# A change to a kernel

A Trainium2 kernel in Tile. Each change is traced through the code before it is run; then its result is given, and at the end why.

## The inputs

From the reference program:

~~~python
D_MODEL = 1024
BATCH = 1
SEQ = 1024
DEPTH = 1
FOX_HEADS = 8
FOX_HEAD_DIM = 64
FOX_WIDTH = FOX_HEADS * FOX_HEAD_DIM
Q_BLOCK = 128
FORGET_BIAS_INIT = 5.0
GMLP_GROUPS = 8
GMLP_GROUP_DIM = 64
GMLP_WIDTH = GMLP_GROUPS * GMLP_GROUP_DIM
GMLP_CHUNK = 128
N_EXPERTS = 32
TOP_K = 4
D_FF = D_MODEL
SWIGLU_LIMIT = 7.0
SWIGLU_ALPHA = 1.702
MOE_BLOCK = 128
PLE_DIM = 256
LN_EPS = 1e-5
DEEPNORM_ALPHA = (2.0 * DEPTH) ** 0.25
DEEPNORM_BETA = (8.0 * DEPTH) ** -0.25
OFF_Q = 0
OFF_K = OFF_Q + FOX_WIDTH
OFF_V = OFF_K + FOX_WIDTH
OFF_F = OFF_V + FOX_WIDTH
OFF_U = OFF_F + FOX_HEADS
OFF_GV = OFF_U + GMLP_WIDTH
OFF_GA = OFF_GV + GMLP_WIDTH
OFF_GB = OFF_GA + D_MODEL
D_IN_PROJ = OFF_GB + D_MODEL
SPLIT_POINTS = (OFF_K, OFF_V, OFF_F, OFF_U, OFF_GV, OFF_GA, OFF_GB)
kernel_name = 'hybrid_fox_gmlp_moe_block'
_first_inputs = setup_inputs
_narrow_inputs = setup_inputs
~~~

The reference program's inputs, by name, type and shape:

~~~text
x: float32 [1, 1024, 1024]
p: float32 [1, 1, 1024, 256]
w_in: float32 [1, 1024, 4616]
b_in: float32 [1, 4616]
gmlp_ln_g: float32 [1, 512]
gmlp_ln_b: float32 [1, 512]
w_spatial: float32 [1, 8, 128, 128]
b_spatial: float32 [1, 8, 128]
w_branch_a: float32 [1, 512, 1024]
w_branch_b: float32 [1, 512, 1024]
w_out: float32 [1, 1024, 1024]
b_out: float32 [1, 1024]
ln1_g: float32 [1, 1024]
ln1_b: float32 [1, 1024]
w_router: float32 [1, 1024, 32]
b_router: float32 [1, 32]
w_gate_up: float32 [1, 32, 1024, 2048]
b_gate_up: float32 [1, 32, 2048]
w_down: float32 [1, 32, 1024, 1024]
b_down: float32 [1, 32, 1024]
ln2_g: float32 [1, 1024]
ln2_b: float32 [1, 1024]
w_ple: float32 [1, 256, 1024]
w_ple_gate: float32 [1, 1024, 1024]
b_ple_gate: float32 [1, 1024]
ln3_g: float32 [1, 1024]
ln3_b: float32 [1, 1024]
~~~

## The kernel

This version passes the check below. Parts that the changes do not touch are left out, as marked.

~~~python
import math
from contextlib import ExitStack
import concourse.bass as bass
import concourse.tile as tile
from concourse import mybir
from concourse.bass import ds
from concourse._compat import with_exitstack
FT = mybir.dt.float32
F16 = mybir.dt.float16
BF = mybir.dt.bfloat16
I32 = mybir.dt.int32
U32 = mybir.dt.uint32
AF = mybir.ActivationFunctionType
OP = mybir.AluOpType
AX = mybir.AxisListType
ET = mybir.EngineType
P = 128
T = 1024
D = 1024
NB = T // P
KB = D // P
E = 32
H = 8
WS = 256.0
# ... lines 25 to 27 left out
OFF_V, OFF_U, OFF_GV, OFF_GA, OFF_GB = 1024, 1544, 2056, 2568, 3592
PICK_TILES, PICK = 4, 26
WIN = [120, 256, 232, 208, 192, 180, 176, 168, 164, 160, 156, 150, 144, 138, 134, 130, 128,
       128, 128, 126, 126, 126, 120, 120, 120, 112, 104, 104, 104, 98, 96, 90]
ORDER = [0, 30, 2, 27, 29, 5, 24, 31, 1, 28, 17, 4, 23, 16, 11, 10, 21, 12, 8, 20, 14, 3, 25, 18, 6, 19, 13, 7, 22, 15, 9, 26]
FULL = [0, 24, 27]
N_T8, N_T4, N_T2 = 15, 16, 4
class Pipe:
    def __init__(self):
        self.n, self.q = 0, {}
    def at(self, delay, f, *args):
        self.q.setdefault(self.n + delay, []).append((f, args))
    def first(self, delay, f, *args):
        self.q.setdefault(self.n + delay, []).insert(0, (f, args))
    def tick(self):
        self.n += 1
        for f, args in self.q.pop(self.n, []):
            f(*args)
# ... lines 46 to 48 left out
class K:
# ... lines 50 to 57 left out
    def t4(self, shape, dtype, name):
        return self.arena.tile(shape, dtype, tag="t4", name=name, bufs=N_T4)
# ... lines 60 to 66 left out
        self.nc.gpsimd.dma_start(t, bass.AP(tensor=src.tensor, offset=src.offset, ap=[[0, P], [1, t.shape[-1]]]))
    def split(self, hi, lo, src, scale):
        nc = self.nc
        nc.scalar.activation(hi, src, AF.Copy, scale=scale)
        nc.vector.scalar_tensor_tensor(lo, src, scale, hi, op0=OP.mult, op1=OP.subtract)
    def stage(self, parts, cols=256, st=None):
        st = st or (self.t4 if cols <= 128 else self.t8)([P, KB, cols], FT, "stage")
# ... lines 74 to 76 left out
    def unit(self, st, cols=256, u=None):
# ... lines 78 to 80 left out
    def stage_half(self, src, kh, st=None):
        st = st or self.t8([P, KB // 2, 512], FT, "stage")
# ... lines 83 to 87 left out
        self.nc.vector.tensor_scalar(b, v.bitcast(I32), 1, None, op0=OP.logical_shift_right)
# ... lines 89 to 121 left out
def consts(k):
# ... lines 123 to 125 left out
    nc.gpsimd.affine_select(out=k.identf, in_=k.identf, compare_op=OP.not_equal, fill=1.0, base=0,
                            pattern=[[-1, P]], channel_multiplier=1)
# ... lines 128 to 131 left out
    nc.gpsimd.affine_select(out=k.tri, in_=k.tri, compare_op=OP.is_ge, fill=0.0, base=0,
                            pattern=[[1, P]], channel_multiplier=-1)
    k.trilm = k.t2([P, P], FT, "trilm")
    nc.gpsimd.memset(k.trilm, 1.0)
    nc.gpsimd.affine_select(out=k.trilm, in_=k.trilm, compare_op=OP.is_ge, fill=0.0, base=0,
                            pattern=[[-1, P]], channel_multiplier=1)
# ... lines 138 to 143 left out
    nc.gpsimd.affine_select(out=k.causal, in_=k.causal, compare_op=OP.is_ge, fill=-1e30, base=0,
                            pattern=[[-1, P]], channel_multiplier=1)
def w_in_unit(k, c0, cols=256):
# ... lines 147 to 169 left out
def pre(k, p):
# ... lines 171 to 188 left out
    def v_stage(s):
        c0 = OFF_V + 260 * s
# ... lines 191 to 193 left out
    st = [v_stage(0)]
# ... lines 195 to 201 left out
    rows = k.t2([32, P], FT, "rows")
# ... lines 203 to 243 left out
    st = []
# ... lines 245 to 282 left out
    def c1():
# ... lines 284 to 313 left out
    def qk_group(c, which, half):
        sl = slice(half * 512, half * 512 + 512)
        bias = bqk[:, 4 * which + c:4 * which + c + 1]
        def fin(ps):
# ... lines 318 to 323 left out
            for h in range(2):
                hs = slice(64 * h, 64 * h + 64)
                for r in range(2):
                    rs = slice(64 * r, 64 * r + 64)
# ... lines 328 to 466 left out
        st, u = parts[-1]
# ... lines 468 to 478 left out
    for c in range(4):
        for j in range(NB):
            items += [(2 * c, NB - 1 - j), (2 * c + 1, j)]
        last.add(items[-1])
# ... lines 483 to 485 left out
    for n, it in enumerate(items):
# ... lines 487 to 492 left out
        if r % 2 == 0 and 2 <= r < 10 and c < 3:
            u = unit_by(st.pop(0) if r == 2 else None, r // 2 - 1)
        if r == 9 and c < 2:
            units["qk", c + 2] = u
            if c == 0:
                st.append(qk_stage(3))
            else:
                st.append(w_in_unit(k, OFF_GA))
# ... lines 501 to 509 left out
        q.tick()
        p.tick()
        a_qk(*it, q)
        for _ in range(2 if r < 3 else 1):
            if fill:
                fill.pop(0)()
    mT = [[k.t8([P, 4, T], F16, "mT") for _ in range(2)] for _ in range(2)]
    wa, wb = a["w_branch_a"][0], a["w_branch_b"][0]
    def branch_stage(j):
        c0 = P * j
        out = []
        if j >= 2:
            out.append(w_in_unit(k, OFF_GA + c0, P))
        out.append(w_in_unit(k, OFF_GB + c0, P))
        out.append(k.stage([(slice(4 * n, 4 * n + 4), w[:, c0:c0 + P].rearrange("(k p) c -> p k c", p=P))
                            for n, w in enumerate((wa, wb))], P))
        return out
    def merge(j, half, tgs, pss):
        for n in range(2):
            nc.vector.scalar_tensor_tensor(tgs[n], tgs[n], 1.0, pss[n], op0=OP.add, op1=OP.mult)
        nc.vector.scalar_tensor_tensor(tgs[0], tgs[0], 1.0 / 16, tgs[1], op0=OP.mult, op1=OP.add)
# ... lines 531 to 534 left out
    def w_out(n):
        uo.append(k.unit(wo.pop(n)))
# ... lines 537 to 539 left out
    us = {0: [k.unit(s, P) for s in sts.pop(0)]}
    sts[1] = branch_stage(1)
    tgs = {}
    def gates(j, half):
        if j < 2:
            tgs[j, half] = [tga[j, half], k.t4([P, 512], FT, "tg")]
        else:
            t = k.t4([P, 2, 512], FT, "tg")
# ... lines 548 to 550 left out
            p.tick()
            q.tick()
        for g in gate_group(us[j][-2], 0, j, 1, half, tgs[j, half][1]):
            g()
    def branches(j, half):
        sl = slice(half * 512, half * 512 + 512)
        pss = []
        for src, b0 in ((aT, 0), (sT, 4)):
            pss.append(k.bank())
            three(nc, pss[-1], 4, lambda b: pair(us[j][-1])(b0 + b), lambda b: (src[0][:, b, sl], src[1][:, b, sl]))
        p.at(1, merge, j, half, tgs.pop((j, half)), pss)
    for j in range(KB + 1):
        for half in range(2):
            p.tick()
            q.tick()
            if j < KB:
                gates(j, half)
            if half == 0:
                if j + 1 < KB:
                    us[j + 1] = [k.unit(s, P) for s in sts.pop(j + 1)]
# ... lines 571 to 576 left out
            p.tick()
            q.tick()
# ... lines 579 to 582 left out
        us.pop(j - 1, None)
    p.tick()
    return mT, uo
GS = 2.0 ** 14
AS = 16.0 * GS
def row_halves(k, src, name):
    nc = k.nc
    t = k.t2([P, D], F16, name)
    r = k.t4([1, D], FT, "brow")
# ... lines 592 to 601 left out
def mid(k, mT, uo, windows, p):
    tc, nc, a = k.tc, k.nc, k.a
    c = k.const
    k.h1d = tc.dram_tile([T + 2 * P, D], FT, name="h1_dram")
    k.acc = tc.dram_tile([T + 2 * P, D], FT, name="acc_dram")
    bout, fill_bout = row_halves(k, a["b_out"], "bout")
    fill_bout()
    g1, b1 = (k.t4([P, D], FT, n) for n in ("g1", "b1"))
# ... lines 610 to 615 left out
    bd = k.t4([96, D], FT, "bd")
    for n in range(3):
        nc.gpsimd.dma_start(bd[32 * n:32 * n + 32], a["b_down"][0])
    bds = k.t4([96, D], F16, "bds")
    nc.scalar.activation(bds, bd, AF.Copy, scale=16.0)
    nc.vector.scalar_tensor_tensor(bds[64:96], bd[64:96], 16.0, bds[64:96], op0=OP.mult, op1=OP.subtract)
    iota = k.iota = c.tile([P, E], FT, name="iota")
    nc.gpsimd.iota(iota, pattern=[[1, E]], base=0, channel_multiplier=0, allow_small_or_imprecise_dtypes=True)
    iotap = k.iotap = c.tile([P, 1], FT, name="iotap")
    nc.gpsimd.iota(iotap, pattern=[[0, 1]], base=0, channel_multiplier=1, allow_small_or_imprecise_dtypes=True)
    k.iota1 = c.tile([P, 256], F16, name="iota1")
    nc.gpsimd.iota(k.iota1, pattern=[[1, 256]], base=1, channel_multiplier=0, allow_small_or_imprecise_dtypes=True)
    k.dummy = c.tile([P, 2], FT, name="dummy")
    for n in range(2):
        nc.vector.tensor_scalar(k.dummy[:, n:n + 1], iotap, float(T + P * n), None, op0=OP.add)
# ... lines 631 to 633 left out
    nc.gpsimd.affine_select(out=tris, in_=ones, compare_op=OP.is_gt, fill=0.0, base=0,
                            pattern=[[1, P]], channel_multiplier=-1)
    qrank = c.tile([E, E], FT, name="qrank")
    for q, (r, _) in enumerate(windows):
        nc.gpsimd.memset(qrank[:, q:q + 1], float(r))
    k.bias = c.tile([P, 16, E], FT, name="bias")
    half = lambda n, m: k.bias[:, n, :m // 2].bitcast(F16)
    keysub, kcsub, eq, diag = k.bias[:E, 0], k.bias[:E, 2, 0:1], k.bias[:E, 2, 1:2], half(1, E)[:E]
    mr1, place1, e1, g1c, e1g = half(6, NB), k.bias[:, 5, :NB], k.bias[:, 8], k.bias[:, 9, :NB], k.bias[:, 10]
    val1 = half(4, 4 * NB).rearrange("p (b v) -> p b v", v=4)
    k.first = k.bias[0:1, 7, 0:1].bitcast(I32)
    tok = c.tile([P, NB], FT, name="tok")
    nc.gpsimd.iota(tok, pattern=[[P, NB]], base=0, channel_multiplier=1, allow_small_or_imprecise_dtypes=True)
    k.val = c.tile([P, NB, 4, E], F16, name="val")
    nc.vector.tensor_copy(k.val[:, :, 0], tok[:, :, None].to_broadcast([P, NB, E]))
    nc.vector.memset(k.val[:, :, 1], 1.0)
    nc.vector.tensor_copy(val1[:, :, 0], tok)
    nc.vector.memset(val1[:, :, 1], 1.0)
    key, kcol, cnt = c.tile([E, E], FT, name="key"), c.tile([E, 2], FT, name="kcol"), c.tile([E, 2], FT, name="cnt")
    rank = c.tile([E, 1], FT, name="rank")
    zero = k.t4([P, D], FT, "zero")
    nc.gpsimd.memset(zero, 0.0)
    for n in range(2):
        nc.gpsimd.dma_start(k.h1d[T + n * P:T + n * P + P, :], zero)
        nc.gpsimd.dma_start(k.acc[T + n * P:T + n * P + P, :], zero)
    W0 = windows[0][1]
    oh1 = k.t4([P, NB, W0], FT, "oh1")
# ... lines 661 to 663 left out
    def load(i):
        h1[i] = k.t4([P, D], FT, "h1")
        nc.sync.dma_start(h1[i], a["x"][0, i * P:(i + 1) * P, :])
    def mix(i, n2):
# ... lines 668 to 678 left out
        def fin():
            nc.vector.scalar_tensor_tensor(x, x, ALPHA * 4.0 * WS, ps, op0=OP.mult, op1=OP.add)
            if n2 and i + 1 < NB:
                k.norm(h1[i], D, g1, b1, EPS * (4.0 * WS) ** 2)
                nc.sync.dma_start(k.h1d[i * P:(i + 1) * P, :], h1[i])
                if i < NB - 2:
                    p.at(2, lambda: turned.append(turn(i)) or i < NB - 3 and p.at(1, lambda: logits(i, turned.pop(0))))
# ... lines 686 to 689 left out
    def last(n2, fin):
        x = h1[NB - 1]
        if not n2:
            end.append(k.small([P, 2, 6], FT, "bn_s"))
        fin()
        nc.vector.bn_stats(end[0][:, n2], x[:, n2 * 512:n2 * 512 + 512])
        if n2:
            k.norm(x, D, g1, b1, EPS * (4.0 * WS) ** 2, end[0], 2)
            nc.sync.dma_start(k.h1d[(NB - 1) * P:NB * P, :], x)
    end, turned = [], []
    def turn(i):
        t = k.t4([P, KB, P], FT, "h1T")
# ... lines 702 to 719 left out
    def choose(i, ps):
        lo = k.small([P, E], FT, "lo", 1)
        nc.vector.tensor_tensor(lo, ps[:, :E], br, op=OP.add)
        k.dump(f"lo{i}", lo)
        top, idx = k.small([P, 8], FT, "top"), k.small([P, 8], U32, "idx")
        nc.vector.max(top, lo)
        nc.vector.max_index(idx, top, lo)
        g4, idf, w = k.small([P, 4], FT, "g4"), k.small([P, 4], FT, "idf"), k.small([P, 2], FT, "gw")
        nc.vector.tensor_scalar(w[:, 0:1], top[:, 0:1], -1.0, None, op0=OP.mult)
        nc.scalar.activation(g4, top[:, 0:4], AF.Exp, bias=w[:, 0:1], accum_out=w[:, 1:2])
        nc.vector.tensor_copy(idf, idx[:, 0:4])
        eq = k.small([P, 4, E], FT, "eq", 1)
        nc.vector.tensor_tensor(eq, iota[:, None, :].to_broadcast([P, 4, E]),
                                idf[:, :, None].to_broadcast([P, 4, E]), op=OP.is_equal)
        nc.vector.reciprocal(w[:, 1:2], w[:, 1:2])
        nc.vector.tensor_scalar(g4, g4, w[:, 1:2], None, op0=OP.mult)
        nc.vector.tensor_tensor(eq, eq, g4[:, :, None].to_broadcast([P, 4, E]), op=OP.mult)
        nc.vector.tensor_reduce(out=G[:, i], in_=eq.rearrange("p f e -> p e f"), axis=AX.X, op=OP.add)
        if i == PICK_TILES - 1:
            gm1.append(chosen(PICK_TILES))
        if i < NB - 3:
            p.at(1, gates, i)
    def chosen(n):
        gm = k.small([P, NB, E], F16, "gm", 1)
        nc.vector.tensor_scalar(gm[:, :n], G[:, :n], 0.0, None, op0=OP.is_gt)
        return gm
    gm1 = []
    def gates(i):
# ... lines 748 to 750 left out
        def fin():
            nc.scalar.activation(gst[0:32, sl], pg[:E, :P], AF.Copy, scale=GS)
            nc.scalar.activation(gst[64:96, sl], pg[:E, :P], AF.Copy, scale=GS)
            nc.vector.scalar_tensor_tensor(gst[32:64, sl], pg[:E, :P], GS, gst[0:32, sl], op0=OP.mult, op1=OP.subtract)
        p.at(1, fin)
        p.at(2, starts.append, lambda: start(i))
    def start(i):
        assert i not in spreads
        t = h1.pop(i)
        for h in range(2):
# ... lines 761 to 763 left out
            p.at(1, nc.vector.scalar_tensor_tensor, t[:, sl], t[:, sl], ALPHA * AS, ps, OP.mult, OP.add)
# ... lines 765 to 772 left out
    def ranks(pcn, ksub, csub):
        nc.vector.scalar_tensor_tensor(key, pcn[:E, :E], 32.0, ksub, op0=OP.mult, op1=OP.subtract)
        nc.vector.scalar_tensor_tensor(kcol[:, 0:1], pcn[:E, E:E + 1], 32.0, csub, op0=OP.mult, op1=OP.subtract)
        nc.vector.tensor_scalar(key, key, kcol[:, 0:1], None, op0=OP.is_gt, op1=OP.add, accum_out=rank)
    def pick1(pcn):
        ranks(pcn, iota[:E], iotap[:E])
        nc.vector.tensor_scalar(eq, rank, float(PICK), None, op0=OP.is_equal)
        nc.vector.tensor_scalar(diag, k.identf[:E, :E], eq, None, op0=OP.mult)
        pk = k.bank()
        nc.tensor.matmul(pk[:1, 64:65], iotap[:E], eq, start=True, stop=True)
# ... lines 783 to 785 left out
        nc.vector.scalar_tensor_tensor(keysub, pk[:E, :E], -65536.0, iota[:E], op0=OP.mult, op1=OP.add)
        nc.vector.scalar_tensor_tensor(kcsub, eq, -65536.0, iotap[:E], op0=OP.mult, op1=OP.add)
    def member(i0, i1):
        for i in range(i0, i1):
            nc.vector.scalar_tensor_tensor(e1g, G[:, i], 1.0, e1, op0=OP.mult, op1=OP.mult, accum_out=g1c[:, i:i + 1])
        nc.vector.tensor_scalar(mr1[:, i0:i1], g1c[:, i0:i1], 0.0, None, op0=OP.is_gt)
    def places(i0, i1):
# ... lines 793 to 797 left out
        def fin():
            sl = slice(i0, i1)
            nc.vector.scalar_tensor_tensor(place1[:, sl], pf[:, sl], 1.0, mr1[:, sl], op0=OP.add, op1=OP.mult)
            for i in range(i0, i1):
                nc.vector.tensor_scalar(oh1[:, i], k.iota1[:, :W0], place1[:, i:i + 1], None, op0=OP.is_equal)
        return fin
    xps = []
    def spread(i, h):
        if not xps:
            xps.extend(k.bank() for _ in range(2))
# ... lines 808 to 814 left out
    def more(n):
        for _ in range(n):
            spread(*todo.pop(0))
    bgu = k.t8([E, 2, D], FT, "bgu")
# ... lines 819 to 822 left out
    for i in range(NB):
        for n2 in range(2):
            p.tick()
            if (i, n2) == (7, 1):
                ps = logits(NB - 3, turned.pop())
# ... lines 828 to 830 left out
            if (i, n2) == (PICK_TILES + 2, 0):
                pcn = counts(PICK_TILES, gm1.pop())
            if (i, n2) == (PICK_TILES + 2, 1):
                pick1(pcn)
                yield
# ... lines 836 to 839 left out
    def step():
        p.tick()
        if starts:
            starts.pop(0)()
    yield
    choose(NB - 3, ps)
    p.tick()
# ... lines 847 to 851 left out
    p.tick()
# ... lines 853 to 863 left out
    yield
    places(7, 8)()
    yield
# ... lines 867 to 870 left out
    nc.vector.tensor_copy(cnt[:, 1:2], iotap[:E])
    perm, perm2 = c.tile([E, E], FT, name="perm"), c.tile([64, E], F16, name="perm2")
    nc.vector.tensor_scalar(perm, qrank, rank, None, op0=OP.is_equal)
    yield xps, oh1
    po = k.bank()
    nc.tensor.matmul(po[:1, :E], iotap[:E], perm, start=True, stop=True)
    k.order = c.tile([1, E], I32, name="order")
# ... lines 878 to 882 left out
    yield
# ... lines 884 to 886 left out
    p.tick()
    k.split(val1[:, :, 2], val1[:, :, 3], g1c, GS)
    yield lambda b: val1[:, b]
# ... lines 890 to 895 left out
    k.place = c.tile([P, NB, E], FT, name="place")
    mr = k.small([P, NB, E], F16, "gm", 1)
    nc.vector.tensor_scalar(mr, prv, 0.0, None, op0=OP.is_gt)
    k.split(k.val[:, :, 2], k.val[:, :, 3], prv, 1.0)
    def turns():
# ... lines 901 to 906 left out
        nc.vector.scalar_tensor_tensor(k.place, ppv, 1.0, mr, op0=OP.add, op1=OP.mult)
        k.dump("place", k.place)
    def biases(kind, v):
        if (kind, v) == ("g", 0):
            pbs.append(k.bank().rearrange("p (n e) -> p n e", n=16))
# ... lines 912 to 916 left out
    def rest():
        return overflow(k, [w for _, w in windows], ones, tris)
    pbs = []
    yield rest, turns, step, biases
N_OVER = 64
def overflow(k, windows, ones, tris):
    tc, nc, c = k.tc, k.nc, k.const
    wrow = c.tile([1, E], FT, name="wrow")
    for r, w in enumerate(windows):
        nc.gpsimd.memset(wrow[:, r:r + 1], float(w))
    one = c.tile([1, 1], FT, name="one")
    nc.vector.memset(one, 1.0)
    yield
    ps = k.bank()
    nc.tensor.matmul(ps[:E, 0:1], wrow, one, start=True, stop=True)
    yield
    first = c.tile([E, NB], FT, name="first")
    nc.gpsimd.iota(first, pattern=[[P, NB]], base=0, channel_multiplier=0, allow_small_or_imprecise_dtypes=True)
    nc.vector.tensor_scalar(first, first, ps[:E, 0:1], None, op0=OP.add)
    act, num, n16 = c.tile([E, NB], FT, name="act"), c.tile([E, 1], FT, name="num"), c.tile([E, 1], F16, name="n16")
    nc.vector.tensor_scalar(act, first, k.rcnt[:, 0:1], None, op0=OP.is_lt, op1=OP.add, accum_out=num)
    nc.vector.tensor_copy(n16, num)
    yield
    nc.tensor.matmul(ps[:E, 4:5], tris[:E, :E], n16, start=True, stop=True)
    nc.tensor.matmul(ps[:1, 8:9], n16, ones[:E, 0:1], start=True, stop=True)
    yield
    k.n_over = c.tile([1, 1], I32, name="n_over")
    nc.vector.tensor_copy(k.n_over, ps[:1, 8:9])
    num2 = c.tile([E, NB], FT, name="num2")
    nc.vector.tensor_scalar(num2, k.iota1[:E, :NB], ps[:E, 4:5], None, op0=OP.add)
    nc.vector.tensor_tensor(num2, num2, act, op=OP.mult)
    oh = k.t4([E, NB, N_OVER], F16, "ohv")
    nc.vector.tensor_tensor(oh, k.iota1[:E, None, :N_OVER].to_broadcast([E, NB, N_OVER]),
                            num2[:, :, None].to_broadcast([E, NB, N_OVER]), op=OP.is_equal)
    vals = c.tile([E, NB, 4], F16, name="ovals")
    nc.vector.memset(vals, 0.0)
    nc.vector.tensor_copy(vals[:, :, 0], k.rcnt[:, 1:2].to_broadcast([E, NB]))
    nc.vector.tensor_copy(vals[:, :, 1], k.iotap[:E].to_broadcast([E, NB]))
    nc.vector.tensor_copy(vals[:, :, 2], first)
    yield
    po = k.bank()
    for j in range(NB):
        nc.tensor.matmul(po[:N_OVER, :4], oh[:, j], vals[:, j], start=j == 0, stop=j == NB - 1)
    yield
    tf, ti = c.tile([N_OVER, 4], FT, name="otf"), c.tile([N_OVER, 4], I32, name="oti")
    nc.vector.tensor_copy(tf, po[:N_OVER, :4])
    nc.vector.tensor_copy(ti, po[:N_OVER, :4])
    k.over_f = tc.dram_tile([N_OVER, 4], FT, name="over_f_dram")
    k.over_i = tc.dram_tile([N_OVER, 4], I32, name="over_i_dram")
    nc.gpsimd.dma_start(k.over_f, tf)
    nc.gpsimd.dma_start(k.over_i, ti)
YS = WS * 16.0
SIG7 = 1.0 / (1.0 + math.exp(-1.702 * 7.0))
def moe(k, windows, m, p):
# ... lines 971 to 973 left out
    nc.vector.memset(k.gscale[:, 0:1], AS / (GS * YS))
    nc.vector.memset(k.gscale[:, 1:2], AS / GS)
    R = len(windows)
    float32 = {q for q, (r, w) in enumerate(windows) if r in FULL and w <= P}
    full = lambda r: r in float32
    windows = {q: w for q, (_, w) in enumerate(windows)}
    bias_of = lambda r, n: k.bias[:, n, r:r + 1] if r != OVER else k.obias[:, n:n + 1]
    reg = {}
    pipe = Pipe()
# ... lines 983 to 986 left out
    def weights(kind, e, u, st=None):
        c0 = 512 * (u // 2) + (D if kind == "u" else 0)
# ... lines 989 to 996 left out
        if kind == "w":
            w = a["w_ple_gate"][0][:, c0:c0 + 512]
        else:
            w = (wdn if kind == "d" else wgu)[ds(e, 1), :, c0:c0 + 512].rearrange("o k c -> (o k) c")
        return k.stage_half(w, u % 2, st)
    seq = []
    for r in range(R):
        for u in range(2):
            seq += [(x, r, 2 * u + kh) for x in "gu" for kh in range(2)]
            if r > 1 and u == (0 if r == R - 1 else 1):
                seq += [("d", r - 1, n) for n in range(4)]
        if r == 0:
            seq += [("d", 0, n) for n in (0, 2, 1, 3)]
    seq[-6:-6] = [("x", R, 0), ("p", R, 0)]
    seq += [("d", R - 1, n) for n in (0, 2, 1, 3)]
    loads = seq + [("w", R, u) for u in range(4)]
    staged, units, seen = {}, {}, set()
    def stage(n, wait=False):
        if n < len(loads) and n not in seen:
            seen.add(n)
# ... lines 1017 to 1021 left out
            staged[n] = weights(kind, expert(r) if r < R else None, u, st)
    def high(n):
        if n < len(loads):
            if loads[n][0] == "p" or loads[n][0] == "d" and full(loads[n][1]):
                units[loads[n]] = staged.pop(n)
# ... lines 1027 to 1039 left out
    def convert(n):
        high(n)
        low(n)
    def win(r):
        return [(w0, min(P, windows[r] - w0)) for w0 in range(0, windows[r], P)]
    idx, gate, xg, xgT, hT, ys = {}, {}, {}, {}, {}, {}
    def onehot(r, place):
        W = windows[r]
        oh = k.t4([P, NB, 256], F16, "oh")
        for b in range(NB):
            nc.vector.tensor_scalar(oh[:, b, :W], k.iota1[:, :W], place(b), None, op0=OP.is_equal)
        return oh
    def pick(r, oh, val):
        out = []
        for w0, n in win(r):
            ps = k.bank()
            for b in range(NB):
                nc.tensor.matmul(ps[:n, :4], oh[:, b, w0:w0 + n], val(b), start=b == 0, stop=b == NB - 1)
            t = k.small([P, 4], FT, "slot_t", 4)
            nc.vector.tensor_copy(t[:n], ps[:n, :4])
            out.append(t)
        return out
    def gather(r, ts, move=True):
        for (w0, n), t in zip(win(r), ts):
            i, g = k.small([P, 1], I32, "slot_i", 10), k.small([P, 1], FT, "slot_g", 10)
            w = k.small([P, 1], FT, "slot_w")
            dummy = k.dummy[:n, w0 // P:w0 // P + 1]
            nc.vector.scalar_tensor_tensor(w[:n], t[:n, 1:2], dummy, t[:n, 0:1], op0=OP.mult, op1=OP.subtract)
            nc.vector.tensor_tensor(i[:n], dummy, w[:n], op=OP.subtract)
            nc.vector.scalar_tensor_tensor(g[:n], t[:n, 2:3], t[:n, 3:4], k.gscale[:n, full(r):full(r) + 1], op0=OP.add, op1=OP.mult)
            idx[r, w0], gate[r, w0] = i, g
            if not move:
                continue
            x = k.t4([P, D], FT, "xg")
# ... lines 1074 to 1081 stand in the diff
            ts = pick(r, oh, lambda b: k.val[:, b, :, r])
            if soon:
                gather(r, ts)
            else:
                p.at(1, gather, r, ts)
        p.at(1 if soon else 2, second)
    def turn(r, w0, n, h, p):
        if r not in xgT:
            xgT[r] = k.t8([P, 2, KB, 256], F16, "xgT")
        t, x = xgT[r], xg[r, w0]
        pt = k.bank()
        for j in range(4):
            b = 4 * h + j
            nc.tensor.transpose(pt[:, j * P:j * P + n], x[:n, b * P:(b + 1) * P], k.identf[:n, :n])
        src = pt.rearrange("p (j t) -> p j t", j=4)[:, :, :n]
        hi, lo = (t[:, s, 4 * h:4 * h + 4, w0:w0 + n] for s in range(2))
        def fin():
            nc.scalar.activation(hi, src, AF.Copy, scale=16.0)
# ... lines 1100 to 1102 left out
    def chunks(kind, r, u):
        if u % 2 == 0:
            n = 4 if windows[r] <= P else 2
            sums[kind, r, u // 2] = [k.bank([P, n, 512 // n]) for _ in range(4 // n)]
        return sums[kind, r, u // 2] if u % 2 == 0 else sums.pop((kind, r, u // 2))
    def columns(r, u, un, x, banks):
        W, n = windows[r], 4 // len(banks)
# ... lines 1110 to 1118 left out
    def s1(kind, r, u, p):
        un = units.pop((kind, r, u))
# ... lines 1121 to 1125 left out
    def take(kind, r, v, banks, p):
        W, n = windows[r], 4 // len(banks)
        if kind == "g":
            zs[r] = [k.t4([P, 4, 256], FT, "z") for _ in range(2)]
# ... lines 1130 to 1135 left out
        z = zs.pop(r)
        if v == 0:
            hT[r] = k.t8([P, KB, 256], FT, "hT") if full(r) else k.t8([P, 2, KB, 256], F16, "hT")
        for i in range(2):
            p.at(i + 1, glu, r, 2 * v + i, z[i][:, :, :W], p)
    def glu(r, u, z, p):
        W = windows[r]
        g, up = z[:, 0:2], z[:, 2:4]
        s = (k.osig if r == OVER else k.t2([P, 2, 256], FT, "sig"))[:, :, :W]
        h = hT[r][:, 2 * u:2 * u + 2, :W] if full(r) else up
        nc.scalar.activation(s, g, AF.Sigmoid, scale=1.702)
        nc.vector.tensor_scalar(up, up, 8.0, -6.0, op0=OP.min, op1=OP.max)
        nc.vector.scalar_tensor_tensor(up, g, 7.0, up, op0=OP.min, op1=OP.mult)
        p.at(1, lambda: nc.vector.scalar_tensor_tensor(h, s, SIG7, up, op0=OP.min, op1=OP.mult))
        if not full(r):
# ... lines 1151 to 1154 left out
    spacer = k.const.tile([1, 1], FT, name="spacer")
    def put(r, w0, n, half, ps):
        if (r, w0) not in ys:
            ys[r, w0] = k.t4([P, D], FT, "y")
        y = ys[r, w0]
        sl = slice(half * 512, half * 512 + 512)
        nc.scalar.activation(y[:n, sl], ps[:n], AF.Copy, scale=gate[r, w0][:n])
        if half:
            nc.gpsimd.memset(spacer, 0.0)
            st = nc.gpsimd.indirect_dma_start(
                out=k.acc, out_offset=bass.IndirectOffsetOnAxis(ap=idx[r, w0][:n, :1], axis=0),
                in_=y[:n], in_offset=None, compute_op=OP.add)
            if w0:
                tc.declare_no_dep(st.ins, sc[-1].ins, reason="other tokens of the same expert")
            sc.append(st)
            del ys[r, w0]
    def s2(r, u, p):
        W = windows[r]
        un, h = units.pop(("d", r, u)), hT[r]
# ... lines 1174 to 1176 left out
        if W <= P:
            if kh == 0:
                yps[r, u // 2] = k.bank()
            ps = yps[r, u // 2] if kh == 0 else yps.pop((r, u // 2))
            o = ps[:W]
            for b in range(4):
                kb, start, stop = 4 * kh + b, kh == 0 and b == 0, kh == 1 and b == 3
                if full(r):
# ... lines 1185 to 1196 left out
        yt = [k.t2([P, 2, 256], FT, "yt") for _ in range(2)]
        def back():
            for w0, n in win(r):
                pt = k.bank()
                for c in range(4):
                    nc.tensor.transpose(pt[:n, c * P:c * P + P], yt[c // 2][:, c % 2, w0:w0 + n], k.identf)
                p.at(1, put, r, w0, n, u // 2, pt)
# ... lines 1204 to 1209 left out
    def ple_turns():
        st = units.pop(("p", R, 0)).rearrange("p a (b c) -> p (a b) c", b=2)
        ple["p"] = k.t8([P, 2, 2, T], F16, "pT")
        for i in range(0, NB, 2):
            pt = k.bank()
            for j in range(4):
                nc.tensor.transpose(pt[:, j * P:(j + 1) * P], st[:, i + j // 2, (j % 2) * P:(j % 2 + 1) * P], k.identf)
            pt = pt.rearrange("p (i k t) -> p k i t", i=2, k=2)
            sl = slice(i * P, (i + 2) * P)
            hi, lo = (ple["p"][:, s, :, sl].rearrange("p k (i t) -> p k i t", i=2) for s in range(2))
            def fin(hi=hi, lo=lo, pt=pt):
                for kk in range(2):
                    k.split(hi[:, kk], lo[:, kk], pt[:, kk], 16.0)
            pipe.at(1, fin)
    def ple_tile(i, h):
        if i % 2 == 0 and h == 0:
            ple[i] = k.t8([P, 2, D], FT, "ple")
            k.pl += [ple[i][:, 0], ple[i][:, 1]]
        ps = k.bank()
        u = units["x", R, 0]
# ... lines 1230 to 1235 stand in the diff
        stage(n)
    next(m)
    for n in range(N_FIRST[0], N_FIRST[1]):
        stage(n)
    for n in range(2):
        high(n)
    next(m)
    low(0, 0)
    next(m)
    low(0, 1)
    (xps, oh1), W = next(m), windows[0]
    xgT[0] = k.t8([P, 2, KB, 256], F16, "xgT")
    for h, pt in enumerate(xps):
        src = pt.rearrange("p (j t) -> p j t", j=4)[:, :, :W]
        if h:
            next(m)
        k.split(*(xgT[0][:, s, 4 * h:4 * h + 4, :W] for s in range(2)), src, 16.0)
    high(2)
    low(1)
    val = next(m)
    oh = k.t4([P, NB, 256], F16, "oh")
    for n in range(3, LEAD):
        high(n)
    nc.scalar.activation(oh[:, :, :W], oh1, AF.Copy)
    for n, (kind, r, u) in enumerate(seq):
        pipe.tick()
        if n + LEAD < len(seq):
            high(n + LEAD)
        if n == 2:
            low(4)
        if n > 1 and n + LEAD - 1 < len(seq):
            low(n + LEAD - 1)
        elif n == 0:
            low(2)
        if n >= 30:
            next(over, None)
        if n == len(seq) - 8:
            fill_bg = post_rows(k)
        if kind == "p":
# ... lines 1275 to 1281 stand in the diff
            if (r, u) == (R - 1, 1):
                convert(len(seq))
            s2(r, u, pipe)
            if r == 0 and u in (1, 3):
                turn(1, 0, windows[1], u // 2, pipe)
        elif kind != "x":
            s1(kind, r, u, pipe)
            if n == 0:
                rest, turns, step, biases = next(m)
            if n == 1:
                biases("g", 0)
                turns()
                find(1, pipe, True)
                gather(0, pick(0, oh, val), False)
                over = rest()
                low(3)
            if n in (3, 5, 7):
                biases(kind, u // 2)
            if n == 4:
                find(2, pipe)
            if r and (kind, u) == ("g", 2):
                find(r + 2, pipe)
            if r and u >= 2 and r + 1 < R:
                i = 2 * (kind == "u") + u - 2
# ... lines 1306 to 1320 stand in the diff
    with tc.For_i(0, n, 1) as it:
        ti, tf = k.small([1, 4], I32, "over_i", 1), k.small([P, 4], FT, "over_f", 1)
        nc.sync.dma_start(ti, k.over_i[ds(it, 1), :])
        nc.sync.dma_start(tf, k.over_f[ds(it, 1), :].to_broadcast([P, 4]))
        e = nc.values_load(ti[0:1, 0:1], engines=[ET.SP], min_val=0, max_val=E - 1)
        sel = k.small([P, E], FT, "over_s", 1)
        nc.vector.tensor_scalar(sel, k.iota, tf[:, 1:2], None, op0=OP.is_equal)
        def choose(out, src, m):
            t = k.t4([P, m, E], FT, "over_p")
            nc.vector.tensor_tensor(t, src, sel[:, None, :].to_broadcast([P, m, E]), op=OP.mult)
            nc.vector.tensor_reduce(out=out, in_=t, axis=AX.X, op=OP.add)
        place, val = k.small([P, NB], FT, "over_pl", 1), k.small([P, NB, 4], F16, "over_v", 1)
        choose(place, k.place, NB)
        nc.vector.tensor_scalar(place, place, tf[:, 2:3], None, op0=OP.subtract)
        nc.vector.tensor_copy(val[:, :, 0:2], k.val[:, :, 0:2, 0])
        for h in range(2, 4):
            half = k.small([P, NB], FT, "over_h", 1)
            choose(half, k.val[:, :, h], NB)
            nc.vector.tensor_copy(val[:, :, h], half)
# ... lines 1340 to 1342 left out
        oh = onehot(OVER, lambda b: place[:, b:b + 1])
        gather(OVER, pick(OVER, oh, lambda b: val[:, b]))
        for h in range(2):
            turn(OVER, 0, P, h, p)
            p.tick()
        k.osig = k.t2([P, 2, 256], FT, "sig")
        st = [k.t8([P, KB // 2, 512], FT, "stage") for _ in range(2)]
        un = [k.t8([P, 2, KB // 2, 512], F16, "unit") for _ in range(2)]
        for m, (kind, u) in enumerate([(x, 2 * v + kh) for v in range(2) for x in "gu" for kh in range(2)]
                                      + [("d", u) for u in range(4)]):
            units[kind, OVER, u] = k.unit(weights(kind, e, u, st[m % 2]), 256, un[m % 2])
            if kind == "d":
                p.drain()
                s2(OVER, u, p)
            else:
                s1(kind, OVER, u, p)
                p.tick()
# ... lines 1360 to 1369 stand in the diff
                pipe.tick()
        pipe.drain()
# ... lines 1372 to 1377 stand in the diff
    k.rows = {}
    for n in ("ln2_g", "ln2_b", "ln3_g", "ln3_b"):
        k.rows[n] = k.t4([P, D], FT, n)
        k.row(k.rows[n], k.a[n][0])
    return fill
def post(k, us, more, p):
    nc, rows = k.nc, k.rows
    h2, hs, pl, zs = {}, {}, k.pl, {}
    def load(i):
        h2[i] = k.t4([P, D], FT, "h2")
        nc.sync.dma_start(h2[i], k.acc[i * P:(i + 1) * P, :])
    su, me, sq, va, y, t = (k.small([P, 2], FT, f"pn{c}", 1) for c in range(6))
    eps, bits = k.small([P, 2], FT, "pn_e", 1), k.small([P, 2], I32, "pn_b", 1)
    halves = k.small([P, 2], FT, "pn_h", 1)
    nc.vector.memset(eps[:, 0:1], EPS * AS * AS)
    nc.vector.memset(eps[:, 1:2], EPS)
    def total(x):
        nc.scalar.activation(k.t2([P, D], F16, "junk"), x, AF.Copy, scale=1.0 / AS, accum_out=su[:, 0:1])
    def means(two, three):
        if two:
            nc.vector.tensor_scalar(me[:, 0:1], su[:, 0:1], -AS / D, None, op0=OP.mult)
        if three:
            nc.vector.tensor_tensor(su[:, 1:2], halves[:, 0:1], halves[:, 1:2], op=OP.add)
            nc.vector.tensor_scalar(me[:, 1:2], su[:, 1:2], -1.0 / D, None, op0=OP.mult)
    def square(c, x):
        nc.scalar.activation(k.t2([P, D], F16, "junk"), x, AF.Square, bias=me[:, c:c + 1], accum_out=sq[:, c:c + 1])
    def rsqrts(two, three):
        c = slice(0 if two else 1, 2 if three else 1)
        v, r, w, b = va[:, c], y[:, c], t[:, c], bits[:, c]
        nc.vector.scalar_tensor_tensor(v, sq[:, c], 1.0 / D, eps[:, c], op0=OP.mult, op1=OP.add)
        nc.vector.tensor_scalar(b, v.bitcast(I32), 1, None, op0=OP.logical_shift_right)
        nc.vector.tensor_scalar(r.bitcast(I32), b, -1.0, 1597463007.0, op0=OP.mult, op1=OP.add)
# ... lines 1410 to 1420 left out
    def apply(x, n, m, r):
        nc.vector.scalar_tensor_tensor(x, x, m, rows[n + "_g"], op0=OP.add, op1=OP.mult)
        nc.vector.scalar_tensor_tensor(x, x, r, rows[n + "_b"], op0=OP.mult, op1=OP.add)
    def turn(i, h):
        if h == 0:
            hs[i] = k.t4([P, 2, KB, P], F16, "h2T")
# ... lines 1427 to 1432 left out
    def gate(i, n2):
        if n2 == 0:
            zs[i] = k.t4([P, D], FT, "zg")
# ... lines 1436 to 1444 left out
        def fin():
            nc.scalar.activation(z[:, sl], ps, AF.Sigmoid, scale=1.0 / (4.0 * WS))
            nc.vector.tensor_tensor(z[:, sl], z[:, sl], pl[i][:, sl], op=OP.mult)
            nc.vector.scalar_tensor_tensor(z[:, sl], h2[i][:, sl], ALPHA, z[:, sl], op0=OP.mult, op1=OP.add,
# ... lines 1449 to 1457 left out
    for i in range(2):
        k.norm(h2[i], D, rows["ln2_g"], rows["ln2_b"], EPS * AS * AS, None, 1 if i else 2)
# ... lines 1460 to 1463 left out
    def finish(i):
        r, m = done.pop(i)
        z = zs.pop(i)
        apply(z, "ln3", m, r[:, 1:2])
        nc.gpsimd.dma_start(k.out[0, i * P:(i + 1) * P, :], z)
    for i in range(NB):
        two, three = i + 2 < NB, i > 0
        f0 = gate(i, 0)
        if three:
            fin()
        if two:
            total(h2[i + 2])
        means(two, three)
# ... lines 1477 to 1481 left out
        if two:
# ... lines 1483 to 1485 left out
        fin = gate(i, 1)
        f0()
        if two or three:
            r, m = rsqrts(two, three)
            if three:
                done[i - 1] = r, m
            if two:
# ... lines 1493 to 1497 left out
    z = zs.pop(NB - 1)
    k.norm(z, D, rows["ln3_g"], rows["ln3_b"], EPS, end, 2, lambda h: nc.sync.dma_start(
        k.out[0, (NB - 1) * P:, 512 * h:512 * h + 512], z[:, 512 * h:512 * h + 512]))
@with_exitstack
def block_kernel(ctx: ExitStack, tc: tile.TileContext, a: dict, out: bass.AP, dbg=None, phases=9, windows=None):
    ctx.enter_context(tc.manual_schedule())
    k = K(ctx, tc, a, out, dbg)
    windows = [(r, (windows or WIN)[r]) for r in ORDER]
    p = Pipe()
    mT, uo = pre(k, p)
    if phases > 1:
        m = mid(k, mT, uo, windows, p)
    if phases > 2:
        us, more = moe(k, windows, m, p)
# ... lines 1512 to 1516 left out
def kernel(**inputs):
# ... lines 1518 to 1526 left out
    out = nc.dram_tensor("out_0_dram", (1, T, D), FT, kind="ExternalOutput").ap()
# ... lines 1528 to 1531 left out
~~~

## The check

Each version is built for the chip and then run in the instruction-level simulator with its race detector on. The run must end, and the outputs must be finite and agree with the reference within bounds. A version can fail by a data race, a semaphore race, a deadlock, NaN or inf, wrong values, a read of memory that it has not written, or a refusal by the build. The simulator fills memory that was never written with NaN and refuses most reads of bytes that still belong to an earlier tile. Tile gives a tile its slot at its first write; tiles of one tag take their slots in the order in which the code first writes them, while other ready work may be reordered; a deadlock over slots is found when the kernel is built.

## Change 1, to the kernel above

~~~diff
--- before.py
+++ after.py
@@ -1074,8 +1074,96 @@
             nc.gpsimd.indirect_dma_start(out=x[:n], out_offset=None, in_=k.h1d,
                                          in_offset=bass.IndirectOffsetOnAxis(ap=i[:n, :1], axis=0))
             xg[r, w0] = x
+    rs = range(FROM, R)
+    chunk = {(r, 0): n + 1 for n, r in enumerate(rs)}
+    for r in rs:
+        if windows[r] > P:
+            chunk[r, P] = len(chunk) + 1
+    NC = len(chunk) + 1
+    slots = {}
+    def table():
+        dram = tc.dram_tile([P * NC, 2], FT, name="slots_dram")
+        tab = slots["t"] = k.t4([P, NC, 2], FT, "slots")
+        tabi = tab.bitcast(I32)
+        nc.gpsimd.memset(tab, 0.0)
+        n1 = len(rs) + 1
+        for n, (c0, c1) in enumerate(((0, n1), (n1, NC))):
+            nc.vector.tensor_copy(tabi[:, c0:c1, 0], k.dummy[:, n:n + 1].to_broadcast([P, c1 - c0]))
+        whole = dram.rearrange("(p c) v -> p c v", c=NC)
+        nc.gpsimd.dma_start(whole, tab)
+        buf = k.t4([P, D], FT, "slot_b")
+        rows = [buf[:, 768 + E * n:768 + E * n + E] for n in range(3)]
+        for n in range(3):
+            nc.gpsimd.memset(rows[n], 0.0)
+        for r in rs:
+            c = chunk[r, 0]
+            nc.gpsimd.memset(rows[0][:, r:r + 1], float(windows[r]))
+            nc.gpsimd.memset(rows[1][:, r:r + 1], float(c - NC))
+            if windows[r] > P:
+                nc.gpsimd.memset(rows[2][:, r:r + 1], float(chunk[r, P] - c - P * NC))
+        size, base, jump = (t[:, None, :].to_broadcast([P, NB, E]) for t in rows)
+        yield
+        key, ok = (buf[:, 256 * n:256 * n + 256].rearrange("p (b e) -> p b e", b=NB) for n in range(2))
+        nc.vector.tensor_tensor(ok, k.place, size, op=OP.is_le)
+        nc.vector.scalar_tensor_tensor(ok, k.place, 0.5, ok, op0=OP.is_gt, op1=OP.mult)
+        nc.vector.scalar_tensor_tensor(key, k.place, P + 0.5, jump, op0=OP.is_gt, op1=OP.mult)
+        nc.vector.scalar_tensor_tensor(key, k.place, float(NC), key, op0=OP.mult, op1=OP.add)
+        nc.vector.tensor_tensor(key, key, base, op=OP.add)
+        nc.vector.tensor_tensor(key, key, ok, op=OP.mult)
+        yield
+        top = buf[:, 512:576].rearrange("p (b j) -> p b j", b=NB)
+        for b in range(NB):
+            nc.vector.max(top[:, b], key[:, b])
+        g = ok
+        nc.vector.scalar_tensor_tensor(g, k.val[:, :, 2], 1.0, k.val[:, :, 3], op0=OP.mult, op1=OP.add)
+        yield
+        eq = k.t4([P, NB, 4, E], FT, "slot_q")
+        vals = buf[:, 576:640].rearrange("p (b j v) -> p b j v", b=NB, j=4)
+        dest = buf[:, 640:672].bitcast(I32).rearrange("p (b j) -> p b j", b=NB)
+        none = buf[:, 672:704].rearrange("p (b j) -> p b j", b=NB)
+        nc.vector.scalar_tensor_tensor(none, top[:, :, 0:4], 0.0, k.iotap[:, :, None].to_broadcast([P, NB, 4]),
+                                       op0=OP.is_equal, op1=OP.mult)
+        nc.vector.scalar_tensor_tensor(dest, none, float(NC), top[:, :, 0:4], op0=OP.mult, op1=OP.add)
+        nc.vector.tensor_copy(vals.bitcast(I32)[:, :, :, 0], k.val[:, :, 0, 0:1].to_broadcast([P, NB, 4]))
+        for b in range(0, NB, 4):
+            o = eq[:, b:b + 4]
+            nc.vector.tensor_tensor(o, key[:, b:b + 4, None, :].to_broadcast([P, 4, 4, E]),
+                                    top[:, b:b + 4, 0:4, None].to_broadcast([P, 4, 4, E]), op=OP.is_equal)
+            nc.vector.tensor_tensor(o, o, g[:, b:b + 4, None, :].to_broadcast([P, 4, 4, E]), op=OP.mult)
+            nc.vector.tensor_reduce(out=vals[:, b:b + 4, :, 1], in_=o, axis=AX.X, op=OP.add)
+            yield
+        old = []
+        for b in range(NB):
+            for j in range(4):
+                nc.gpsimd.memset(spacer, 0.0)
+                st = nc.gpsimd.indirect_dma_start(
+                    out=dram, out_offset=bass.IndirectOffsetOnAxis(ap=dest[:, b, j:j + 1], axis=0),
+                    in_=vals[:, b, j], in_offset=None)
+                for o in old:
+                    tc.declare_no_dep(st.ins, o, reason="no two tokens have one place, and what has none isn't read")
+                old.append(st.ins)
+                if j % 2:
+                    yield
+        nc.gpsimd.dma_start(tab, whole)
+        yield
+        nc.vector.tensor_scalar(tab[:, :, 1], tab[:, :, 1], AS / (GS * YS), None, op0=OP.mult)
+        for r in rs:
+            if full(r):
+                c = chunk[r, 0]
+                nc.vector.tensor_scalar(tab[:, c:c + 1, 1], tab[:, c:c + 1, 1], YS, None, op0=OP.mult)
+    def fetch(r):
+        for w0, n in win(r):
+            c = chunk[r, w0]
+            i = idx[r, w0] = slots["t"].bitcast(I32)[:, c, 0:1]
+            gate[r, w0] = slots["t"][:, c, 1:2]
+            x = xg[r, w0] = k.t4([P, D], FT, "xg")
+            nc.gpsimd.indirect_dma_start(out=x[:n], out_offset=None, in_=k.h1d,
+                                         in_offset=bass.IndirectOffsetOnAxis(ap=i[:n, :1], axis=0))
     def find(r, p, soon=False):
         if r >= R:
+            return
+        if r >= FROM:
+            p.at(2, fetch, r)
             return
         oh = onehot(r, lambda b: k.place[:, b, r:r + 1])
         def second():
@@ -1230,6 +1318,7 @@
         three(nc, ps, 2, pair(ple["p"], slice(i * P, (i + 1) * P)), lambda b: tuple(u[:, s, 2 * b + h] for s in range(2)))
         pipe.at(1, nc.scalar.activation, k.pl[i][:, h * 512:(h + 1) * 512], ps, AF.Copy, 0.0, 1.0 / (16.0 * WS))
     k.pl = []
+    tables = table()
     ple_tiles = [(i, h) for i in range(NB) for h in range(2)]
     next(m)
     for n in range(N_FIRST[0]):
@@ -1275,7 +1364,7 @@
             ple_turns()
         elif kind == "d":
             if (r, u) == (R - 1, 1):
-                for _ in range(2):
+                for _ in range(3):
                     ple_tile(*ple_tiles.pop(0))
             if r in (0, R - 1) and u == 1:
                 pipe.drain()
@@ -1306,15 +1395,22 @@
                 ws = win(r + 1)
                 if i % 2 < len(ws):
                     turn(r + 1, *ws[i % 2], i // 2, pipe)
+        if n >= 12:
+            next(tables, None)
         if n < 14:
             step()
         if n == 14:
             p.drain()
-    for _ in range(3):
+    convert(len(seq) + 1)
+    pipe.tick()
+    for n, m in enumerate((2, 2, 2, 1)):
+        if n < 2:
+            convert(len(seq) + 2 + n)
+        if n == 2:
+            fill_bg()
+        for _ in range(m):
+            ple_tile(*ple_tiles.pop(0))
         pipe.tick()
-        for _ in range(2):
-            ple_tile(*ple_tiles.pop(0))
-    convert(len(seq) + 1)
     pipe.drain()
     windows[OVER] = P
     n = nc.values_load(k.n_over[0:1, 0:1], min_val=0, max_val=N_OVER)
@@ -1360,10 +1456,7 @@
         p.drain()
     us = []
     def more():
-        for n in range(2, 4):
-            convert(len(seq) + n)
         us.extend(units.pop(("w", R, u)) for u in range(4))
-        fill_bg()
         for n, t in enumerate(ple_tiles):
             ple_tile(*t)
             if n % 2:
@@ -1372,6 +1465,7 @@
         del units["x", R, 0]
     return us, more
 LEAD, N_AHEAD, N_FIRST = 4, 6, (4, 8)
+FROM = 5
 OVER = "over"
 def post_rows(k):
     k.bg, fill = row_halves(k, k.a["b_ple_gate"], "bg")
~~~

### Trace

1. Hunks in order.
- Hunk 1 adds `rs`, `chunk`, `NC`, `slots`, the generator `table()` and `fetch(r)`. New storage: DRAM tile `slots_dram`, and `t4` tiles `slots`, `slot_b`, `slot_q`. New work on VectorE and GpSimd (32 indirect scatters). `find` sends r >= FROM to `fetch`.
- Hunk 2 creates `tables = table()`.
- Hunk 3: 3 `ple_tile` calls instead of 2 at (R-1, 1).
- Hunk 4: `next(tables, None)` for n >= 12; the tail moves the converts of the "w" units and `fill_bg()` ahead of the overflow loop.
- Hunk 5 removes those calls from `more()`.
- Hunk 6: `FROM = 5`.

2. Sizes. R = 32, `rs` = 5..31, 27 entries, chunks 1..27. Ranks by ORDER with WIN > 128 are 1..15 (`WIN[15]` = 130, `WIN[16]` = 128). Of these, rank 2 (q=2) lies below FROM; q=0,1,3,4 hold ranks 0, 30, 27, 29. So 14 second chunks, 28..41, and NC = 42. `n1` = 28. `tab` is 42×2×4 = 336 bytes per partition; `eq` is 8×4×32×4 = 4096 bytes, equal to a [P, D] fp32 `t4` tile. The tag does not grow.

3. Layout of `buf` (1024 columns): key 0:256, ok/g 256:512, top 512:576, vals 576:640, dest 640:672, none 672:704, rows 768:864. Nothing overlaps, and each range is written before its first read: rows by memsets, `ok`, `key`, `top` by `max`, `none`, `dest`, both columns of `vals`. `tab` is fully memset before `whole` reads it.

4. Timing of the generator. Yields: 1 setup, 2 key, 3 top, 4-5 eq, 6-21 scatters, 22 the read-back, then the scaling on call 23. Call k runs at n = 11 + k, so the scaling is traced at the end of n = 34. In `seq`: r=0 takes n 0..11 (8 + 4 d), r=1 takes 12..19, r=2 takes 20..27 with d1 at 28..31, r=3 starts at 32. `find(r + 2)` fires at ("g", u=2), offset 4: for r=3 that is n = 36. `p.at(2, fetch, 5)` runs at n = 38, after 34. The table is complete before the first fetch.

5. Index arithmetic. For place p (1-based) <= 128: key = p·NC + c − NC = (p−1)·NC + c, row p−1, chunk c of `"(p c) v"`. For p > 128: key = p·NC + c2 − c − 128·NC + c − NC = (p−129)·NC + c2. Largest value 127·42+41 = 5375 < 5376, exact in fp32. Keys of distinct experts differ, as the chunk differs. Entries with top = 0 get dest = partition·NC, chunk 0, which no `fetch` reads. Their `eq` sums over all zero-key experts, finite junk. `k.place`, `k.val` were written at n <= 1. Dummy rows T+p for first chunks and T+P+p for second chunks match `k.dummy[:n, w0 // P]`; their gate is 0. Gate scales match `gscale`: AS/(GS·YS), times YS for full experts, all with w <= P. The values close.

6. The scatters: do two of them write the same bytes? Scatter (b, j) sends partition p to row p·NC whenever token (b, p) has fewer than j+1 placed experts with q >= 5. Tokens routed to q = 0..4 (the first expert alone has a window of 120) make this common: the j=3 scatters of b=0 and b=1 very probably share a partition with top = 0, and both write the 8 bytes of row p·42. `tc.declare_no_dep(st.ins, o, ...)` against every entry of `old` removes the write-after-write edge between each such pair. The Trainium skill, DMA: Bandwidth & Descriptors, states that two DMAs on one queue are not ordered and only the completion semaphore orders them. The `spacer` memset is a GpSimd engine instruction and waits on no DMA. The passing use in `put` drops an edge between disjoint rows (dummy rows differ by w0); here the rows coincide. The reason string concedes the overlap ("isn't read"). Unread junk does not harm the values, but two unordered writes to one DRAM address remain. Within one DMA the indices are unique, since row p·NC differs by partition. The read-back `dma_start(tab, whole)` and the first write of `whole` carry no dropped edge. This is a real unordered overlap, unless the detector honours the declaration or other waits happen to order the 32 DMAs.

7. Operand legality. The Trainium skill, DVE: scalar operands, raw-bit mode, write accounting and state across instructions, mentions 3-D patterns for the two-tensor layout. `key[:, b:b + 4, None, :].to_broadcast([P, 4, 4, E])` has 3 free dims (steps 32, 0, 1). `top[:, b:b + 4, 0:4, None]` has 3 free dims (8, 1, 0). Both fit, and the passing `choose` uses 2 free dims. `scalar_tensor_tensor(g, k.val[:, :, 2], 1.0, k.val[:, :, 3])` has 2 free dims with steps 128 and 1 on its inputs; `none` reads `top[:, :, 0:4]` and a broadcast, 2 free dims; `dest` writes int32 from fp32, as `gather` does. All inputs start at partition 0, none is in PSUM. `vals[:, b, j]` is fp32 like `dram`, so no cast touches the int bits; token bits are denormals in fp32 view but move only by DMA, and the scaling touches column 1 only.

8. Slots of `t4` (16). `tab` now lives from n = 12 to the last scatter-add; `buf` lives to n = 32, `eq` to n = 16. `oh` tiles vanish for r >= 5. At the tail `post_rows` holds 4 rows plus `brow`, beside `z`, `y`, and `tab` is still live; `fill_bg()` now runs earlier and frees `brow` before the loop. The full live set depends on lines left out and cannot be formed.

9. Tail and `t8` (15). `ple_tiles` has 16 entries: before, 2 + 6 = 8 were popped ahead of the loop (4 `ple` tiles); now 3 + 7 = 10 (5 tiles), leaving 6 for `more()`. All four "w" units now exist before `For_i`, instead of two units and two stages; a unit replaces its stage. Live across the loop: 4 units, 5 ple, pT, unit x = 11; the loop adds xgT, hT, 2 stages, 2 units = 6, total 17 against 15. Correction by the passing code: 2 units + 2 staged + 4 ple + pT + x = 12, plus 6 = 18 would also exceed 15, so some of these tiles are not live together or not `t8`; `unit` and `stage` bodies are left out. The count changes from 12 (wrongly added: 2+2+4+1+1 = 10) to 11: the passing total is 16, the new one 17. Since 16 > 15 passes, the model overcounts by at least one (xgT is dead once hT's second phase ends, but they overlap). One more held tile is a possible slot deadlock; the printed lines do not settle it.

10. Weighing. Values, indices, initialisation and generator timing close. The slot deadlock of step 9 would appear first, at build, but is only possible and rests on unseen lines. The overlap in step 6 follows from printed lines: the scatters into `slots_dram` share chunk-0 rows and `declare_no_dep` strips their ordering. The forecast is a data race on DRAM between those scatters, with a build failure as second candidate.

Verdict before the run: it fails with a data race (chance of passing: 30 in 100).

### Result

The version failed with a data race.

~~~text
RaceCondition: Single-core race (core 0)
WRITE(slots_dram_9202) without proper synchronization with prior op WRITE(slots_dram_9202) that updates DMASW5_49 to 80, but this WRITE only waited on DMASW5_49 >= 64. Both are SDMA packets (numbered per (queue, engine) ring, over the whole run, in the order their producers registered them): prior is packet #37 on SWDGE queue 0 (qPoolDynamic) engine 0; current is packet #38 on SWDGE queue 0 (qPoolDynamic) engine 0: same ring (engine 0), but no packet from #37 up to (not including) #38 carries DMB or WB, and a bit on the later packet itself orders nothing before it. Remedy: DMB or WB on the ear [cut]
Prior Instruction I-9703 :  PL DMACopy wait:S[DMASW5_49]>=64 out=[dt.float32@slots_dram_9202_set:[[2, 5376], [1, 2]]] in=[dt.float32@slot_b_9208_set+580:[[1024, 128], [1, 2]], dt.int32@slot_b_9208_set+642:[[1024, 128], [1, 1]], R[Pool_last_index_9701]] queue=qPoolDynamic mode=Copy oob_is_err=True cce_op=AluOpType.bypass single_packet=False ant_dge_precooked=False  update:S[DMASW5_49]+=16
Current Instruction I-9707 :  PL DMACopy out=[dt.float32@slots_dram_9202_set:[[2, 5376], [1, 2]]] in=[dt.float32@slot_b_9208_set+582:[[1024, 128], [1, 2]], dt.int32@slot_b_9208_set+643:[[1024, 128], [1, 1]], R[Pool_last_index_9705]] queue=qPoolDynamic mode=Copy oob_is_err=True cce_op=AluOpType.bypass single_packet=False ant_dge_precooked=False  update:S[DMASW6_49]+=16
~~~

## Trying a fix

Step 6 found this: I-9703 and I-9707 are scatters (b=0, j=2) and (b=0, j=3), by offsets 580/642 and 582/643. Both write the same `slots_dram` row p·NC, without ordering. Each empty entry needs its own row, so that `declare_no_dep` becomes true. The remedy text is cut.

~~~diff
--- before.py
+++ after.py
@@ -1083,5 +1083,5 @@
     slots = {}
     def table():
-        dram = tc.dram_tile([P * NC, 2], FT, name="slots_dram")
+        dram = tc.dram_tile([P * NC + 4 * NB * P, 2], FT, name="slots_dram")
         tab = slots["t"] = k.t4([P, NC, 2], FT, "slots")
         tabi = tab.bitcast(I32)
@@ -1090,5 +1090,5 @@
         for n, (c0, c1) in enumerate(((0, n1), (n1, NC))):
             nc.vector.tensor_copy(tabi[:, c0:c1, 0], k.dummy[:, n:n + 1].to_broadcast([P, c1 - c0]))
-        whole = dram.rearrange("(p c) v -> p c v", c=NC)
+        whole = dram[:P * NC, :].rearrange("(p c) v -> p c v", c=NC)
         nc.gpsimd.dma_start(whole, tab)
         buf = k.t4([P, D], FT, "slot_b")
@@ -1102,4 +1102,7 @@
             if windows[r] > P:
                 nc.gpsimd.memset(rows[2][:, r:r + 1], float(chunk[r, P] - c - P * NC))
+        spare = buf[:, 704:736]
+        nc.gpsimd.iota(spare, pattern=[[P, 4 * NB]], base=P * NC, channel_multiplier=1,
+                       allow_small_or_imprecise_dtypes=True)
         size, base, jump = (t[:, None, :].to_broadcast([P, NB, E]) for t in rows)
         yield
@@ -1122,7 +1125,7 @@
         dest = buf[:, 640:672].bitcast(I32).rearrange("p (b j) -> p b j", b=NB)
         none = buf[:, 672:704].rearrange("p (b j) -> p b j", b=NB)
-        nc.vector.scalar_tensor_tensor(none, top[:, :, 0:4], 0.0, k.iotap[:, :, None].to_broadcast([P, NB, 4]),
+        nc.vector.scalar_tensor_tensor(none, top[:, :, 0:4], 0.0, spare.rearrange("p (b j) -> p b j", b=NB),
                                        op0=OP.is_equal, op1=OP.mult)
-        nc.vector.scalar_tensor_tensor(dest, none, float(NC), top[:, :, 0:4], op0=OP.mult, op1=OP.add)
+        nc.vector.scalar_tensor_tensor(dest, none, 1.0, top[:, :, 0:4], op0=OP.mult, op1=OP.add)
         nc.vector.tensor_copy(vals.bitcast(I32)[:, :, :, 0], k.val[:, :, 0, 0:1].to_broadcast([P, NB, 4]))
         for b in range(0, NB, 4):
~~~

Empty entries go to row 5376 + 128·(4b + j) + p, at most 9471 of 9472 rows; placed ones keep distinct rows below 5376. Thus no two scatters share bytes, and `whole` reads only initialised rows. Columns 704:736 of `buf` were free, so no slot grows. The main risk is that the dropped edges also hide the read-back's waits on earlier scatters, or that a later fault shows; the arithmetic favours a pass. Chance of passing: 72 in 100.

The patched version passed the check.

The run confirms that one junk row per empty entry, 4096 more rows of `slots_dram`, removes the overlap; the patched version was not run on a chip. It also clears the forecast's worry: the read-back raised no race although the edges between scatters stay dropped. The patch cures the fault. It adds no wait between the scatters; it costs DRAM space, 32 columns of `slot_b` that were free, and one `iota`.

## Why change 1 failed

The check reports two unordered writes to the same bytes as a race even when no result uses the bytes. By the Trainium skill, DMA: Bandwidth & Descriptors, a write after an earlier DMA's write is not ordered by their common queue; a wait on the earlier DMA's completion semaphore orders it. So `declare_no_dep` between two writes is sound only where they are disjoint or something else orders them. Before the change `put` kept to this: its two windows of an expert hold different tokens, and their dummy rows differ by `k.dummy` column.

The writes are unordered on a chip too, but `fetch` reads only chunks 1..41, so no result depends on which one lands, although the read-back copies chunk 0 into `tab` as well: only the checker objects.

The trace in hindsight. Step 6 decided it, with the right cause. Step 2 holds. Step 9 is false in "(4 `ple` tiles)" and "(5 tiles)": `ple_tile` takes one `t8` tile only at even `i` with `h == 0`, so one tile serves four entries, 8 entries take 2 tiles and 10 take 3. With its other counts kept, its totals become 8 + 6 = 14 before and 9 + 6 = 15 after, within the 15 slots, so its conclusion that the model overcounts falls too. Its sum "= 12" was also wrong, as it noted itself. Steps 8 and 9 rested on left-out lines; the build succeeded, so no slot deadlock occurred. The doubt in step 6 whether the detector honours `declare_no_dep` is settled: it does not excuse overlapping writes. The patched version keeps every `declare_no_dep` and passes once the rows are disjoint.

To carry over. When `declare_no_dep` drops the edge between indirect scatters, check that their index sets are disjoint across DMAs, or that another wait orders the DMAs, including the junk rows used for entries with no destination.
